# A change to a kernel

A Trainium2 kernel in raw Bass. Each change is traced through the code before it is run; then its result is given, and at the end why.

## The inputs

From the reference program:

~~~python
D_MODEL = 1024
BATCH = 1
SEQ = 512
DEPTH = 4
N_MIXERS = 3
N_MLA_LAYERS = (DEPTH + 2) // 3
N_SWA_LAYERS = (DEPTH + 1) // 3
N_FOX_LAYERS = DEPTH // 3
BLOCK = 128
NEG_INF = -1e30
RMS_EPS = 1e-6
LN_EPS = 1e-5
DEEPNORM_ALPHA = (2 * DEPTH) ** 0.25
DEEPNORM_BETA = (8 * DEPTH) ** -0.25
MLA_HEADS = 16
MLA_NOPE_DIM = 64
MLA_ROPE_DIM = 32
MLA_V_DIM = 64
MLA_Q_RANK = 384
MLA_KV_RANK = 256
ROPE_THETA = 10000.0
MLA_WIDTH = MLA_HEADS * MLA_V_DIM
MLA_IN = MLA_Q_RANK + MLA_KV_RANK + MLA_ROPE_DIM + MLA_WIDTH
SWA_Q_HEADS = 16
SWA_KV_HEADS = 4
SWA_GROUP = SWA_Q_HEADS // SWA_KV_HEADS
SWA_HEAD_DIM = 64
WINDOW = 128
SWA_WIDTH = SWA_Q_HEADS * SWA_HEAD_DIM
SWA_KV_WIDTH = SWA_KV_HEADS * SWA_HEAD_DIM
SWA_IN = 2 * SWA_WIDTH + 2 * SWA_KV_WIDTH
FOX_HEADS = 16
FOX_HEAD_DIM = 64
FOX_WIDTH = FOX_HEADS * FOX_HEAD_DIM
FOX_IN = 4 * FOX_WIDTH + FOX_HEADS
DEPTH_2 = 1
HEAD_DIM = 64
MIX_WIDTH = D_MODEL
GROUP_WIDTH = MIX_WIDTH // 4
CONV_WIDTH = 3
IDX_HEADS = 8
def setup_inputs(seed=0):
    out = dict(first_inputs(seed))
    for name, value in second_inputs(seed + 1).items():
        if name != "x":
            out[name + "_2"] = value
    return out
def setup_inputs(seed=0):
    import zlib
    import numpy as np
    out = dict(_drawn_inputs(seed))
    spreads = {}
    factors = {'mla_q_norm': 8.0, 'mla_kv_norm': 8.0, 'swa_sinks': 7.72, 'g_ple_2': 23.548}
    for name, (base, spread) in spreads.items():
        noise = np.random.default_rng([zlib.crc32(name.encode()), seed]).standard_normal(out[name].shape)
        drawn = base * np.exp(spread * noise) if base else spread * noise
        out[name] = jnp.asarray(drawn.astype(out[name].dtype))
    for name, factor in factors.items():
        out[name] = (out[name] * factor).astype(out[name].dtype)
    return out
~~~

## The kernel

This version passes the check below. Parts that the changes do not touch are left out, as marked.

~~~python
from contextlib import ExitStack
import numpy as np
import concourse.bass as bass
from concourse import mybir
F32 = mybir.dt.float32
F32R = mybir.dt.float32r
I32 = mybir.dt.int32
ALU = mybir.AluOpType
ACT = mybir.ActivationFunctionType
P = 128
S = 512
T = S // P
# ... lines 13 to 19 left out
BIG = 1e32
HD = 64
# ... lines 22 to 35 left out
REL_L = 640
BUCKETS = 32
# ... lines 38 to 46 left out
def plan_units(w):
    units = []
    def tile(name, src, c0, n=P):
        units.append((name, KD, n, [(None, 0, n, reads(src, c0, c0 + n))], 0))
    def values(src, c0):
        for half in range(2):
            units.append(("v", KD // 2, 256, [(None, 0, 256, reads(src[half * 512:(half + 1) * 512, :], c0, c0 + 256))], 0))
# ... lines 54 to 56 left out
    def mla(j):
        w_in, wq, wkv = w["mla_w_in"][j], w["mla_w_q_up"][j], w["mla_w_kv_up"][j]
        for i in range(5):
            tile("c", w_in, i * P)
        units.append(("krope", KD, P, [(None, 0, QH, reads(w_in, QR + KVR - HD, QR + KVR + ROPE))], 1))
        def gate(i):
            tile("gate", w_in, QR + KVR + ROPE + i * P)
        def queries(h):
            units.append(("q_up", QR // P, 2 * P,
                          [(None, i * P, QH, reads(wq, (h + i) * QH, (h + i + 1) * QH)) for i in range(2)], 1))
        for i in MLA_GATES[0]:
            gate(i)
        for g in range(HEADS // GROUP):
            queries(GROUP * g)
            for i in MLA_GATES[1].get(g, ()):
                gate(i)
            loads = []
            for k in range(KVR // P):
                src = wkv[k * P:(k + 1) * P, g * 512:(g + 1) * 512].rearrange("p (h c) -> p h c", c=2 * HD)
                loads += [(k, 0, 256, src[:, :, 0:HD]), (k, 256, 256, src[:, :, HD:2 * HD])]
            units.append(("kv_up", KVR // P, 512, loads, 0))
            queries(GROUP * g + 2)
        rows("out", w["mla_w_out"][j], KD)
    mla(0)
# ... lines 81 to 83 left out
    values(swa, D + 256)
# ... lines 85 to 91 left out
    for g in range(4):
        for i in range(2):
            tile("q", fox, (2 * g + i) * P)
            tile("k", fox, D + (2 * g + i) * P)
            if i == 0:
                values(fox, 2 * D + 256 * g)
# ... lines 98 to 100 left out
    mla(1)
# ... lines 102 to 113 left out
    for base in (dq, cq):
        for i in range(2):
            tile("q", w_in, base + i * P)
            tile("k", w_in, base + 256 + i * P)
            if i == 0:
                values(w_in, base + 512)
# ... lines 120 to 128 left out
def build(nc, w, consts, out):
    units = plan_units(w)
    ctx = ExitStack()
    with ctx:
# ... lines 133 to 140 left out
        V = sb("V", [P, T, 256])
        VV = [V, sb("V_odd", [P, T, 256])]
        G = sb("G", [P, 8, S])
        PB = sb("PB", [P, 4096])
        misc = sb("misc", [P, 1152])
# ... lines 146 to 165 left out
        rel_t = sb("rel_t", [BUCKETS + 1, 8])
        scratch = nc.dram_tensor("rel_scratch", [8, P, REL_L], F32, kind="Internal").ap()
# ... lines 168 to 174 left out
        SB = [PB[:, 0:1280], PB[:, 1280:2560]]
        PT = PB[:, 2560:3840]
        vec = [PB[:, 0:1024], PB[:, 1024:2048]]
        YT = PB[:, 2048:3072]
        HT = PB[:, 3072:4096]
# ... lines 180 to 202 left out
        xt_hi, xt_lo = sem("xt_hi"), sem("xt_lo")
# ... lines 204 to 207 left out
        win_in, tri_in, pool_in, p_in, rel_in, onehot_in, rel_dma = (
            sem(n) for n in ("win_in", "tri_in", "pool_in", "p_in", "rel_in", "onehot_in", "rel_dma"))
# ... lines 210 to 213 left out
        own = sem("own")
# ... lines 215 to 225 left out
        class Count:
            def __init__(self):
# ... lines 228 to 233 left out
                self.xt = 0
# ... lines 235 to 246 left out
            n_fix += 2 * unit[4]
            fix_at.append(n_fix)
        def view(t, u, ring):
            _, nk, ncol, _, _ = units[u]
            return t[:, u % ring, 0:nk * ncol].rearrange("p (k n) -> p k n", k=nk)
        def groups_stored(eng, n):
            for b in range(2):
                if (n + 1 - b) // 2:
                    eng.wait_ge(bank_free[b], (n + 1 - b) // 2)
        class Head:
            def __init__(self, q, k, rows, vb, v, keys, scale, bias, dst, gate=None, sink=None, sel=False, packed=0):
                self.q, self.k, self.rows, self.vb, self.v, self.keys, self.scale = q, k, rows, VV[vb], v, keys, scale
                self.bias, self.dst, self.gate, self.sink, self.sel, self.p0 = bias, dst, gate, sink, sel, packed
                self.window = keys is WINDOW_KEYS
                self.at = [sum(keys[:t]) for t in range(T)]
                self.pn = [256, 256, 256, 128] if self.window else [512, 384, 256, 128]
                self.pt = [0, self.pn[0], self.pn[0] + self.pn[1] + 128, self.pn[0] + self.pn[1]]
            def score(self, b, t):
                return SB[b][:, self.at[t]:self.at[t] + self.keys[t]]
            def tiles(self, j):
                return range(j, min(j + 2, T) if self.window else T)
        def causal(h):
            return lambda t: zmask[:, S - CAUSAL_KEYS[t]:S]
        def o_mla(i):
            return (OTh, OTl, 5 + i) if i < 3 else (XTh, XTl, i)
        def mla_heads():
            return [Head(i % 4, 4 + i % 4, QH, i // 4 % 2, i % 4 * HD, CAUSAL_KEYS, MLA_SCALE, causal(i),
                         (*o_mla(i // 2), HD * (i % 2)), gate=i // 2) for i in range(HEADS)]
        def swa_heads():
            return [Head(i % 4, 4 + i // 4, HD, 0, i // 4 * HD, WINDOW_KEYS, SCALE,
                         lambda t, i=i: misc[:, 256 + 256 * (i % 2) + (128 if t == 0 else 0):512 + 256 * (i % 2)],
                         (OTh, OTl, i // 2, HD * (i % 2)), gate=i // 2, sink=i)
                    for i in range(HEADS)]
        def fox_heads():
            return [Head(i % 4, 4 + i % 4, HD + 2, i // 4 % 2, i % 4 * HD, CAUSAL_KEYS, SCALE, causal(i),
                         (OTh, OTl, i // 2, HD * (i % 2)), gate=i // 2) for i in range(HEADS)]
        def rel_heads():
            return [Head(i % 4, 4 + i % 4, HD, i // 4, i % 4 * HD, CAUSAL_KEYS, SCALE,
                         lambda t, h=(i + 4) % 8: G[:, h, S - CAUSAL_KEYS[t]:S],
                         (OTh, OTl, (6, 4)[i // 4] + i % 4 // 2, HD * (i % 2)), sel=i >= 4) for i in range(8)]
        SEL = [None, misc[:, 0:256], misc[:, 256:640], misc[:, 640:1152]]
        WORK = SEL
        RELU = [PB[:, 896:1408], PB[:, 1408:1920]]
        CONV_A, CONV_H, CONV_Y = PB[:, 1920:2432], PB[:, 2446:2960], PB[:, 2976:3488]
        POOL_B = [PB[:, 1920:2448], PB[:, 2448:2976], PB[:, 2976:3504]]
        POOL_W = [PB[:, 3840 + P * c:3840 + P * (c + 1)] for c in range(2)]
# ... lines 293 to 299 stand in the diff
        Y3 = V[:, :, :].rearrange("p a b -> p (a b)")
        V2 = V[:, :, :].rearrange("p (c a) b -> p c (a b)", c=2)
        ff_dst = [(QKh, QKl, m) if m < 8 else (OTh, OTl, m - 8) for m in range(KF_A)]
        ff_dst += [(QKh, QKl, m) for m in range(KF - KF_A)]
        CONSTANTS = [(zmask[:, :], consts["zmask"]),
                     (sink[:, :], w["swa_sinks"][0].partition_broadcast(P)),
                     (bf[:, :], w["fox_b_f"]), (pool_s[:, :], w["pool_scale_2"]), (rel_t[0:BUCKETS, :], w["rel_bias_2"]),
                     (conv_w[:, :, :], w["conv_w_2"]), (qg[:, :, 0:3], w["mla_q_norm"]), (qg[:, :, 3:5], w["mla_kv_norm"])]
        N_CST = 16 * len(CONSTANTS)
        @block.tensor
        def _(pe):
            c = Count()
            def three(o, ah, al, bh, bl, first, last):
                nc.tensor.matmul(o, ah, bh, start=first, stop=False, skip_group_check=True)
                nc.tensor.matmul(o, ah, bl, start=False, stop=False, skip_group_check=True)
                return nc.tensor.matmul(o, al, bh, start=False, stop=last, skip_group_check=True)
            def unit(name):
                assert units[c.u][0] == name, (name, units[c.u][0])
                pe.wait_ge(lo_done, c.u + 1)
                h, l = view(w_hi, c.u, RING), view(w_lo, c.u, RING)
                c.u += 1
                return h, l
            def begin():
                if c.g >= 2:
                    pe.wait_ge(bank_free[c.g % 2], c.g // 2)
                return bank[PROJ + c.g % 2]
            def end(mm):
                mm.then_inc(grp, 1)
                c.g += 1
            def released():
                gone.append((grp, c.g))
            def tile(name, n0=0, src=(XTh, XTl)):
                h, l = unit(name)
                o = begin()
                nk, m = h.shape[1], h.shape[2]
                for k in range(nk):
                    mm = three(o[0:m, 0:S - n0], h[:, k, :], l[:, k, :], src[0][:, k, n0:S], src[1][:, k, n0:S],
                               k == 0, k == nk - 1)
                end(mm)
                released()
            ready, ready_v = {}, {}
            def head_tile(name, *heads):
                tile(name)
                for h in heads:
                    ready[c.head + h] = c.g
            def values(head=0):
                parts = [unit("v"), unit("v")]
                for half in range(2):
                    o = begin()
                    for t in (2 * half, 2 * half + 1):
                        ts = slice(t * P, (t + 1) * P)
                        for k in range(KD):
                            h, l = parts[k // 4]
                            mm = three(o[:, 256 * (t % 2):256 * (t % 2) + 256], XTh[:, k, ts], XTl[:, k, ts],
                                       h[:, k % 4, :], l[:, k % 4, :], k == 0, k == KD - 1)
                    end(mm)
                released()
                released()
                ready_v[c.head + head] = c.g
# ... lines 359 to 420 left out
            def out_rows(name, n, src, first=True, last=True, turned=None, lag=1):
# ... lines 422 to 445 left out
                pe.wait_ge(xt_lo, c.xt)
            def turn_tile(t, src, ready=None):
# ... lines 448 to 452 left out
                for half in range(2):
# ... lines 454 to 458 left out
                    c.xt += 1
            def of(*tiles):
                return lambda k, ts: (tiles[0][:, k, ts], tiles[1][:, k, ts])
            def mla(j):
# ... lines 463 to 467 left out
                for t in range(T):
                    for n, (lo, hi) in enumerate(((0, 3), (3, 5))):
                        for k in range(lo, hi):
                            mm = nc.tensor.matmul(o[:, T * n + t:T * n + t + 1],
                                                  PB[:, S * k + t * P:S * k + (t + 1) * P], ones[:, 0:1],
# ... lines 473 to 488 left out
                    for i in range(2):
                        o = begin()
                        for k in range(3):
                            mm = three(o[:, :], h[:, k, i * P:(i + 1) * P], l[:, k, i * P:(i + 1) * P],
                                       OTh[:, k, :], OTl[:, k, :], k == 0, k == 2)
                        end(mm)
                    released()
                    ready[c.head + h0] = c.g
                def keys_values(h0):
                    h, l = unit("kv_up")
                    for pair in range(2):
                        o = begin()
                        for k in range(2):
                            mm = three(o[:, :], h[:, k, pair * P:(pair + 1) * P], l[:, k, pair * P:(pair + 1) * P],
                                       OTh[:, 3 + k, :], OTl[:, 3 + k, :], k == 0, k == 1)
                        end(mm)
                    for half in range(2):
                        o = begin()
                        for t in (2 * half, 2 * half + 1):
                            ts = slice(t * P, (t + 1) * P)
                            for k in range(2):
                                mm = three(o[:, 256 * (t % 2):256 * (t % 2) + 256], OTh[:, 3 + k, ts], OTl[:, 3 + k, ts],
                                           h[:, k, 256:512], l[:, k, 256:512], k == 0, k == 1)
                        end(mm)
                    released()
                    ready[c.head + h0] = ready_v[c.head + h0] = c.g
                def between(i):
                    g, step = i // GROUP + 1, i % GROUP
                    if g == GROUP:
                        return
                    if step == 0:
                        queries(GROUP * g)
                    if step < len(MLA_GATES[1].get(g, ())):
                        tile("gate")
                    if step == 2:
                        keys_values(GROUP * g)
                    if step == 3:
                        queries(GROUP * g + 2)
                queries(0)
                keys_values(0)
                queries(2)
                pe.wait_ge(kr_done, 6 * (j + 1))
                attention(mla_heads(), between)
                out_rows("out", KD, lambda k, ts: tuple(part[:, o_mla(k)[2], ts] for part in o_mla(k)[:2]), turned=(lambda t: HT) if j else (lambda t: x_tok[:, t, :]),
                         lag=2 if j else 1)
            pe.wait_ge(ident_in, 16)
# ... lines 535 to 540 stand in the diff
            for n in range(2):
# ... lines 542 to 551 stand in the diff
                        head_tile("q", i + GROUP, i + GROUP + 1)
                    else:
                        tile("gate")
            for i in range(GROUP):
                between(i - GROUP)
            attention(swa_heads(), between)
            out_rows("out", KD, of(OTh, OTl), turned=lambda t: x_tok[:, t, :])
            tile("f")
            o = begin()
            pe.wait_ge(fx, 1)
            for t in range(T):
                mm = nc.tensor.transpose(o[:, HEADS * t:HEADS * (t + 1)], FL[:, t * P:(t + 1) * P], ident[0:HEADS, 0:HEADS])
            end(mm)
            o = begin()
            groups_stored(pe, c.g)
            pe.wait_ge(tri_in, 16)
            for t in range(T):
                mm = nc.tensor.matmul(o[0:HEADS, t * P:S], FT[:, t, :], TRI[:, 0:S - t * P], start=(t == 0), stop=(t == T - 1),
                                      skip_group_check=True)
            end(mm)
            def between(i):
                if i < HEADS - GROUP:
                    h, step = i + GROUP, i % GROUP
                    if step % 2 == 0:
                        head_tile("q", h, h + 1)
                        head_tile("k", h, h + 1)
                    elif step == 1:
                        values(h - 1)
                    else:
                        tile("gate")
                        tile("gate")
            for i in range(GROUP):
                between(i - GROUP)
            attention(fox_heads(), between)
            out_rows("out", KD, of(OTh, OTl), turned=lambda t: x_tok[:, t, :])
            mla(1)
            tile("ik")
            h, l = unit("iw")
            o = begin()
            for t in range(1, T):
                for k in range(KD):
                    ts = slice(t * P, (t + 1) * P)
                    mm = three(o[:, IDX_HEADS * (t - 1):IDX_HEADS * t], XTh[:, k, ts], XTl[:, k, ts],
                               h[:, k, :], l[:, k, :], k == 0, k == KD - 1)
            end(mm)
            released()
# ... lines 598 to 621 left out
            def between(i):
                if i < GROUP:
# ... lines 624 to 627 left out
                    elif step == 1:
                        values(h - 1)
# ... lines 630 to 643 left out
            for cc in range(2):
                o = begin()
                pe.wait_ge(p_in, 16)
                for t in range(T):
                    mm = nc.tensor.transpose(o[:, t * P:(t + 1) * P], misc[:, 256 * t + cc * P:256 * t + (cc + 1) * P], ident[:, :])
# ... lines 649 to 678 left out
        def _(sp):
            sp.dma_start(ident[:, :], consts["ident"]).then_inc(ident_in, 16)
# ... lines 681 to 699 left out
        def _(act):
# ... lines 701 to 713 left out
            def advance(n=1):
                for _ in range(n):
                    if not c.early:
                        split(c.u + LEAD)
                    c.early = False
                    c.u += 1
# ... lines 720 to 733 left out
            def pair(slot):
                o = group()
                hi(QKh[0:HD, slot, :], o[0:HD, :])
                hi(QKh[0:HD, slot + 1, :], o[HD:P, :])
# ... lines 738 to 745 left out
            def values(half, vb=0):
                o = group()
                stored(nc.scalar.activation(VV[vb][:, 2 * half:2 * half + 2, :], o[:, :].rearrange("p (t n) -> p t n", t=2), ACT.Copy))
            def value_units(vb=0):
                advance()
                for half in range(2):
                    values(half, vb)
                advance()
# ... lines 754 to 804 left out
            def turned_tile(t):
                ts = slice(t * P, (t + 1) * P)
                for half in range(2):
                    act.wait_ge(xt_done, c.xt + 1)
                    c.xt += 1
# ... lines 810 to 812 left out
            def layer_tail():
                advance(KD - LEAD)
# ... lines 815 to 819 left out
                advance(LEAD)
                turned_tile(T - 1)
            def deviation(parts, ready=None):
                if ready:
                    act.wait_ge(*ready)
                for lo, n, src, scale, e in parts:
                    ins = nc.scalar.activation(dev[:, c.dev % 4, lo:lo + n], src, ACT.Sqrt, bias=eps[:, e:e + 1], scale=scale)
                ins.then_inc(dev_done, 1)
                c.dev += 1
            def rms(src):
                act.wait_ge(dev_done, c.dev)
                nc.scalar.activation(G[:, 0:2, :].rearrange("p a b -> p (a b)"), src, ACT.Square, accum_out=sqs[:, 0:1])\
                    .then_inc(own, 1)
                c.own += 1
                deviation([(0, 1, sqs[:, 0:1], 1.0 / D, 0)], (own, c.own))
            def x_squares(t):
                act.wait_ge(x_new, c.sq + 1)
                c.sq += 1
                rms(x_tok[:, t, :])
            def y_squares(t, last_saved):
                if last_saved and t == T - 1:
                    act.wait_ge(y_sum, 1)
                    src = YT
                else:
                    act.wait_ge(y_done, c.tile + 1)
                    src = banks[:, 2 * t:2 * t + 2, :].rearrange("p a b -> p (a b)")
                c.tile += 1
                rms(src)
            def ln_deviation():
                c.ln += 1
                deviation([(0, 1, mv[:, 1:2], 1.0, 1)], (ln_var, c.ln))
            def normed_tail(n, y=True, last_saved=False):
                advance(n - LEAD)
                for t in range(T + 2):
                    if t < T:
                        if y:
                            y_squares(t, last_saved)
                        else:
                            ln_deviation()
                    if 0 < t <= T:
                        x_squares(t - 1)
                    if t == T + 1:
                        advance(LEAD)
                    if t >= 2:
                        turned_tile(t - 2)
                if not y:
                    c.tile += T
            def mla(j):
# ... lines 868 to 875 stand in the diff
                rotary(group(), 4, nope=False)
                for s in range(3):
                    if s == 0:
                        act.wait_ge(g_hi, c.hi)
                    nc.scalar.activation(QKh[HD:QH, 5 + s, :], QKh[HD:QH, 4, :].bitcast(F32), ACT.Copy).then_inc(kr_done, 1)
                o = group()
                deviation([(0, T, o[:, 0:T], 1.0 / QR, 0), (T, T, o[:, T:2 * T], 1.0 / KVR, 0)])
                for i in MLA_GATES[0][:2]:
                    advance()
                    gate(i)
                c.g += 2
                for i in range(5):
                    act.wait_ge(c_tmp, 5 * j + i + 1)
                    nc.scalar.activation(OTh[:, i, :], G[:, i, :], ACT.Copy).then_inc(c_hi, 1)
                advance()
                gate(MLA_GATES[0][2])
                act.wait_ge(c_lo, 5 * (j + 1))
                advance()
                gate(MLA_GATES[0][3])
                def queries(h):
                    slots_free(h - 3)
                    advance()
                    for i in range(2):
                        rotary(group(), (h + i) % GROUP)
                def keys_values(h):
                    slots_free(h - 1)
                    advance()
                    for p2 in range(2):
                        pair(4 + 2 * p2)
                    for half in range(2):
                        values(half, h // GROUP % 2)
                def between(i):
                    g, step = i // GROUP + 1, i % GROUP
                    if g == GROUP:
                        return
                    if step == 0:
                        queries(GROUP * g)
                    gates = MLA_GATES[1].get(g, ())
                    if step < len(gates):
                        advance()
                        gate(gates[step])
                    if step == 2:
                        keys_values(GROUP * g)
                    if step == 3:
                        queries(GROUP * g + 2)
                queries(0)
                keys_values(0)
                queries(2)
                attention(mla_heads(), between)
                vectors(3 * j, w["ln_g"][3 * j], w["ln_b"][3 * j], *([w["g_mix_pre_2"][0]] if j else []))
                if j:
                    normed_tail(KD, y=False)
                else:
                    layer_tail()
            for t in range(T):
                turned_tile(t)
# ... lines 932 to 950 stand in the diff
                    if i % 2 == 0:
                        slots_free(i + 1)
                        pair((i + GROUP) % GROUP)
                    else:
                        gate((i + GROUP) // 2)
            for i in range(GROUP):
                between(i - GROUP)
            attention(swa_heads(), between)
            vectors(1, w["ln_g"][1], w["ln_b"][1])
            layer_tail()
            act.wait_ge(xt_lo, c.xt)
            act.dma_start(misc[HD:P, 0:S], consts["rope"]).then_inc(rope_in[1], 16)
            act.dma_start(TRI, consts["tri"]).then_inc(tri_in, 16)
            advance()
            o = group()
            act.wait_ge(cst, N_CST)
            stored(nc.scalar.activation(FZ, o[0:HEADS, :], ACT.Identity, bias=bf[:, 0:1]))
            groups_stored(act, c.g)
            nc.scalar.activation(FA, FZ, ACT.Abs).then_inc(own, 1)
            act.wait_ge(own, c.own + 1)
            nc.scalar.activation(FE, FA, ACT.Exp, scale=-1.0).then_inc(own, 1)
            act.wait_ge(own, c.own + 2)
            nc.scalar.activation(FA, FE, ACT.Ln, bias=1.0).then_inc(own, 1)
            c.own += 3
            o = group()
            stored(nc.scalar.activation(FT, o[:, 0:T * HEADS].rearrange("p (t h) -> p t h", t=T), ACT.Copy))
            o = group()
            hi(OTh[0:HEADS, 7, :], o[0:HEADS, :], scale=1.0 / SCALE)
            hi(OTh[0:HEADS, 6, :], o[0:HEADS, :], scale=-1.0 / SCALE)
            def gate_rows(g, p):
                h, n = GROUP * g + 2 * p, 2 if g else GROUP
                for dst, src in ((QKh[64:65, 2 * p:2 * p + n, :], OTh[h:h + n, 7, :]),
                                 (QKl[64:65, 2 * p:2 * p + n, :], OTl[h:h + n, 7, :]),
                                 (QKh[65:66, 4 + 2 * p:4 + 2 * p + n, :], OTh[h:h + n, 6, :]),
                                 (QKl[65:66, 4 + 2 * p:4 + 2 * p + n, :], OTl[h:h + n, 6, :])):
                    act.dma_start(dst.bitcast(F32), src.bitcast(F32)).then_inc(aug_in[p], 16)
            groups_stored(act, c.g)
            act.wait_ge(fx_m, 2)
            act.wait_ge(g_hi, c.hi)
            gate_rows(0, 0)
            for dst, src in ((QKh, OTh[32:36, 7, :]), (QKl, OTl[32:36, 7, :])):
                act.dma_start(dst[65:66, 0:4, :].bitcast(F32), src.bitcast(F32)).then_inc(aug_in[0], 16)
                act.dma_start(dst[64:65, 4:8, :].bitcast(F32), src.bitcast(F32)).then_inc(aug_in[0], 16)
            def between(i):
                if i < HEADS - GROUP:
                    h, step = i + GROUP, i % GROUP
                    if step % 2 == 0:
                        slots_free(i + 1)
                        if i >= 0:
                            gate_rows(h // GROUP, step // 2)
                        for slot in (step, 4 + step):
                            advance()
                            pair(slot)
                    elif step == 1:
                        value_units(h // GROUP % 2)
                    else:
                        for n in (h // 2 - 1, h // 2):
                            advance()
                            gate(n)
# ... lines 1010 to 1014 left out
            mla(1)
            act.wait_ge(xt_lo, c.xt)
            act.dma_start(V2, consts["counts"]).then_inc(pool_in, 16)
            nc.scalar.activation(PB[:, 3840:4096], zmask[:, 0:256], ACT.Copy).then_inc(own, 1)
# ... lines 1019 to 1023 left out
            for h in range(8):
                src = scratch[h].rearrange("q l -> (q l)")[P - 1:P - 1 + P * (REL_L - 1)]
                act.dma_start(G[:, h, :], src.rearrange("(q l) -> q l", l=REL_L - 1)[:, 0:S]).then_inc(rel_in, 16)
            advance()
            hi(QKh[:, 4, :], group()[:, :])
            advance()
            stored(nc.scalar.activation(iw_t[:, :, :], group()[:, 0:3 * IDX_HEADS].rearrange("p (t h) -> p t h", t=3), ACT.Copy))
            for i in range(4):
                advance()
# ... lines 1033 to 1042 left out
            for cc in range(2):
                advance()
                stored(nc.scalar.activation(CONV_A, group()[:, :], ACT.Copy))
                advance()
                c.g += 1
                advance()
                c.g += 1
                from_tmp(OTh[:, cc, :])
            for cc in range(2):
                advance()
# ... lines 1053 to 1057 left out
            def between(i):
                if i < GROUP:
                    h, step = i + GROUP, i % GROUP
                    if step % 2 == 0:
                        slots_free(i + 1)
                        for slot in (step, 4 + step):
                            advance()
                            pair(slot)
                    elif step == 1:
                        value_units(h // GROUP % 2)
# ... lines 1068 to 1071 left out
            act.dma_start(misc[:, 0:D].rearrange("p (t n) -> p t n", t=T),
                          w["p_2"][0, 0].rearrange("(t p) n -> p t n", p=P)).then_inc(p_in, 16)
            normed_tail(KD)
            for lo, hi_m in ((0, KF_A), (KF_A, KF)):
                for m in range(lo, hi_m):
                    advance()
                    stored(nc.scalar.activation(SG[m % 2], group()[:, :], ACT.Silu))
                    advance()
# ... lines 1080 to 1082 left out
                if lo == 0:
                    advance(hi_m)
# ... lines 1085 to 1091 left out
            advance(KD + 2)
# ... lines 1093 to 1098 left out
        def _(dve):
# ... lines 1100 to 1114 left out
            def pair(slot):
                o = group()
                lo(QKl[0:HD, slot, :], o[0:HD, :], QKh[0:HD, slot, :])
                stored(lo(QKl[0:HD, slot + 1, :], o[HD:P, :], QKh[0:HD, slot + 1, :]))
# ... lines 1119 to 1121 left out
            def rotate(i):
                o = group()
                ra, rb = ROT[i][:, 0:S], ROT[i][:, S:2 * S]
                nc.vector.tensor_tensor(ra, o[HD:QH, :], misc[HD:QH, 0:S], ALU.mult)
                link(nc.vector.tensor_tensor(rb, o[QH:P, :], misc[QH:P, 0:S], ALU.mult))
# ... lines 1127 to 1142 left out
            def attention(heads, between=None):
                a0 = c.head
                def maxima(i):
# ... lines 1146 to 1149 left out
                    if hd.window:
                        slope = 2.0 ** (-8.0 * (hd.sink + 1) / HEADS)
                        link(nc.vector.tensor_scalar(misc[:, 256 + 256 * (i % 2):512 + 256 * (i % 2)], misc[:, 0:256],
# ... lines 1153 to 1214 left out
            def low(t):
                ts = slice(t * P, (t + 1) * P)
                for half in range(2):
                    dve.wait_ge(xt_hi, c.xt + 1)
                    c.xt += 1
                    ks = slice(4 * half, 4 * half + 4)
                    nc.vector.tensor_tensor(XTl[:, ks, ts], bank[2 * t + half][:, :].rearrange("p (k n) -> p k n", k=4),
                                            XTh[:, ks, ts].bitcast(F32), ALU.subtract).then_inc(xt_lo, 1)
# ... lines 1223 to 1242 left out
            def ln_tail(i):
                xt0[0] = c.xt
# ... lines 1245 to 1266 left out
            def rms_tail(n, last_saved=False):
                xt0[0] = c.xt
# ... lines 1269 to 1284 left out
            def mla(j):
# ... lines 1286 to 1297 left out
                for i in MLA_GATES[0][:2]:
                    gate(i)
                for i0, n in ((0, 3), (3, 2)):
                    o = group()
                    for i in range(i0, i0 + n):
                        ins = nc.vector.scalar_tensor_tensor(G[:, i, :], G[:, i, :], qg[:, j, i:i + 1], o[:, :],
                                                             ALU.mult, ALU.mult)
                        ins.then_inc(c_tmp, 1)
                    dve.wait_ge(c_tmp, 5 * j + i0 + n)
                    stored(nc.vector.memset(nt[:, :], 0.0))
                for i in range(5):
                    dve.wait_ge(c_hi, 5 * j + i + 1)
                    nc.vector.tensor_tensor(OTl[:, i, :], G[:, i, :], OTh[:, i, :].bitcast(F32), ALU.subtract).then_inc(c_lo, 1)
                for i in MLA_GATES[0][2:]:
                    gate(i)
                def queries(h):
                    slots_free(h - 3)
                    groups_stored(dve, c.g)
                    outs = [rotate(0), rotate(1)]
                    for i in range(2):
                        rotated(*outs[i], (h + i) % GROUP)
                def keys_values(h):
                    slots_free(h - 1)
                    for p2 in range(2):
                        pair(4 + 2 * p2)
                    c.g += 2
                def between(i):
                    g, step = i // GROUP + 1, i % GROUP
                    if g == GROUP:
                        return
                    if step == 0:
                        queries(GROUP * g)
                    gates = MLA_GATES[1].get(g, ())
                    if step < len(gates):
                        gate(gates[step])
                    if step == 2:
                        keys_values(GROUP * g)
                    if step == 3:
                        queries(GROUP * g + 2)
                queries(0)
                keys_values(0)
                queries(2)
                attention(mla_heads(), between)
                ln_tail(3 * j)
            for t in range(T):
                low(t)
# ... lines 1344 to 1354 stand in the diff
                    if i % 2 == 0:
                        slots_free(i + 1)
                        pair((i + GROUP) % GROUP)
                    else:
                        gate((i + GROUP) // 2)
            for i in range(GROUP):
                between(i - GROUP)
            attention(swa_heads(), between)
            ln_tail(1)
            c.g += 1
            nc.vector.memset(OTh[32:64, 7, :].bitcast(F32), 1.0).then_inc(fx_m, 1)
            nc.vector.memset(OTl[32:64, 7, :].bitcast(F32), 0.0).then_inc(fx_m, 1)
            dve.wait_ge(own, 3)
            nc.vector.scalar_tensor_tensor(FL, FZ, 0.0, FA, ALU.min, ALU.subtract).then_inc(fx, 1)
            c.g += 1
            o = group()
            c.hi += 2
            dve.wait_ge(g_hi, c.hi)
            for ch, s in ((7, 1.0 / SCALE), (6, -1.0 / SCALE)):
                ins = nc.vector.scalar_tensor_tensor(OTl[0:HEADS, ch, :], o[0:HEADS, :], s, OTh[0:HEADS, ch, :].bitcast(F32),
                                                     ALU.mult, ALU.subtract)
            stored(ins)
            def between(i):
                if i < HEADS - GROUP:
                    step = i % GROUP
                    if step % 2 == 0:
                        slots_free(i + 1)
                        for slot in (step, 4 + step):
                            pair(slot)
                    elif step == 1:
                        c.g += 2
                    else:
                        gate((i + GROUP) // 2 - 1)
                        gate((i + GROUP) // 2)
            for i in range(GROUP):
                between(i - GROUP)
            attention(fox_heads(), between)
            ln_tail(2)
            mla(1)
            o = group()
            stored(lo(QKl[:, 4, :], o[:, :], QKh[:, 4, :]))
            c.g += 1
            for i in range(4):
                o = group()
                stored(lo(QKl[:, i, 0:S - P], o[:, 0:S - P], QKh[:, i, 0:S - P]))
            groups_stored(dve, c.g)
# ... lines 1401 to 1421 left out
            nc.vector.memset(PB[:, 2446:2448], 0.0)
# ... lines 1423 to 1467 left out
            def between(i):
                if i < GROUP:
                    step = i % GROUP
                    if step % 2 == 0:
                        slots_free(i + 1)
                        for slot in (step, 4 + step):
                            pair(slot)
                            top(3)
                    elif step == 1:
                        c.g += 2
                        top(4)
                    if i == GROUP - 2:
                        top(48)
                        link(nc.vector.tensor_scalar(misc[:, :], misc[:, :], TAKEN / 2, NEG, ALU.is_gt, ALU.mult))
                    elif i >= 0:
                        top(3)
            for i in range(GROUP):
                between(i - GROUP)
            attention(rel_heads(), between)
            rms_tail(4)
            for lo_m, hi_m in ((0, KF_A), (KF_A, KF)):
                for m in range(lo_m, hi_m):
                    c.g += 1
                    o = group()
                    groups_stored(dve, c.g - 1)
                    h, l, ch = ff_dst[m]
                    nc.vector.tensor_tensor(otmp[:, :], o[:, :], SG[m % 2], ALU.mult).then_inc(g_tmp, 1)
                    stored(lo(l[:, ch, :], otmp[:, :], h[:, ch, :]))
            dve.wait_ge(y3, 2)
            rms_tail(5, last_saved=True)
            for cc in range(2):
                o = group()
                stored(lo(QKl[:, cc, :], o[:, :], QKh[:, cc, :]))
            for t in range(T):
                dve.wait_ge(ple_sg, t + 1)
                if t:
                    dve.wait_ge(fin, t)
                dve.wait_ge(y_done, c.tile + min(2 * t + 3, 2 * T))
                for half in range(2):
                    hs = slice(half * S, half * S + S)
                    ins = nc.vector.tensor_tensor(YT[:, hs], bank[2 * t + half][:, :], G[:, 2 * t + half, :], ALU.mult)
                link(ins)
                nc.vector.tensor_tensor(x_tok[:, t, :], x_tok[:, t, :], YT, ALU.add).then_inc(fin, 1)
        @block.gpsimd
        def _(pool):
            for dst, src in CONSTANTS:
                pool.dma_start(dst, src).then_inc(cst, 16)
            pool.memset(eps[:, 0:1], RMS_EPS)
            pool.memset(eps[:, 1:2], LN_EPS)
# ... lines 1517 to 1523 stand in the diff
                    _, nk, ncol, _, _ = units[u]
                    pool.wait_ge(raw_in[u % RAW], raw_at[u])
                    v = w_raw[:, u % RAW, 0:nk * ncol].rearrange("p (a n) -> p a n", n=P)
                    pool.tensor_copy(v[:, :, QH:QH + 16], v[:, :, HD + 16:QH]).then_inc(fixed, 1)
                    pool.tensor_copy(v[:, :, QH + 16:P], v[:, :, HD:HD + 16]).then_inc(fixed, 1)
            pool.wait_ge(pool_cst, 2)
            fix(0)
            for u in range(NU):
                fix(u + 1)
                pool.wait_ge(hi_done, u + 1)
                pool.tensor_tensor(view(w_lo, u, RING), view(w_raw, u, RAW), view(w_hi, u, RING).bitcast(F32),
                                   ALU.subtract).then_inc(lo_done, 1)
_INS = ["x", "ln_g", "ln_b", "mla_w_in", "mla_q_norm", "mla_w_q_up", "mla_kv_norm", "mla_w_kv_up", "mla_w_out",
        "swa_w_in", "swa_sinks", "swa_w_out", "fox_w_in", "fox_b_f", "fox_w_out", "p_2", "rel_bias_2", "g_mix_pre_2",
        "w_in_2", "conv_w_2", "pool_w_2", "pool_scale_2", "w_out_2", "g_mix_post_2", "g_ffn_pre_2", "w_gate_up_2",
        "w_down_2", "g_ffn_post_2", "g_ple_2", "w_ple_gate_2", "w_ple_proj_2"]
def tables():
    f = np.float32
    q, k = np.arange(P)[:, None], np.arange(P)[None, :]
    zmask = np.zeros((P, S), f)
    zmask[:, S - P:] = np.where(k <= q, f(0), f(NEG))
    tri = np.ones((P, S), f)
    tri[:, 0:P] = (k >= q).astype(f)
    inv = f(10000.0) ** (-np.arange(0, ROPE, 2, dtype=f) / f(ROPE))
    ang = (np.arange(S, dtype=f)[:, None] * inv[None, :]).T.astype(f)
    cos, sin = np.cos(ang).astype(f), np.sin(ang).astype(f)
    rope = np.concatenate([cos, cos, -sin, sin])
    dist = q + P - np.arange(2 * P)[None, :]
    window = np.where((dist >= 0) & (dist < P), dist, BIG).astype(f)
    counts = np.zeros((P, 2, S), f)
    for i, n in enumerate((2, 4, 8, 16)):
        counts[HD * (i % 2):HD * (i % 2) + HD, i // 2, :] = f(1) / np.minimum(np.arange(S) + 1, n).astype(f)
    d = S - 1 - np.arange(REL_L)
    exact = BUCKETS // 2
    large = exact + (np.log(np.maximum(d, 1).astype(f) / f(exact)) / f(np.log(P / exact)) * f(BUCKETS - exact)).astype(np.int32)
    bucket = np.where(d < exact, np.maximum(d, 0), np.minimum(large, BUCKETS - 1))
    onehot = np.zeros((BUCKETS + 1, REL_L), f)
    onehot[bucket[d >= 0], np.nonzero(d >= 0)[0]] = 1.0
    onehot[BUCKETS, d < 0] = NEG
    return {"ident": np.eye(P, dtype=f), "zmask": zmask, "tri": tri, "rope": rope, "window": window, "counts": counts,
            "onehot": onehot}
def kernel(**inputs):
    cols = {n: np.asarray(inputs[n]) for n in ("mla_q_norm", "mla_kv_norm", "fox_b_f", "pool_scale_2", "rel_bias_2", "conv_w_2")}
    inputs = dict(inputs)
    inputs["mla_q_norm"] = cols["mla_q_norm"].reshape(2, 3, P).transpose(2, 0, 1)
    inputs["mla_kv_norm"] = cols["mla_kv_norm"].reshape(2, 2, P).transpose(2, 0, 1)
# ... lines 1570 to 1576 left out
    arrays, w, consts = {}, {}, {}
    for group, names in ((w, {n: inputs[n] for n in _INS}), (consts, tables())):
# ... lines 1579 to 1583 left out
    build(nc, w, consts, out)
    r = _run(nc, [arrays], core_ids=[0])
    return r.results[0]["out_dram"]
~~~

## The check

Each version is built for the chip and then run in the instruction-level simulator with its race detector on. The run must end, and the outputs must be finite and agree with the reference within bounds. A version can fail by a data race, a semaphore race, a deadlock, NaN or inf, wrong values, a read of memory that it has not written, or a refusal by the build. The simulator fills memory that was never written with NaN and refuses most reads of bytes that still belong to an earlier tile. The race detector takes semaphore waits and drains, with what follows from them, as order. Queue order serves between TensorE's matmuls and transposes, except in the row-tile case below; on another engine it does not order a compute instruction's write after an earlier compute instruction's read, whatever the distance. It also counts as data races, when nothing orders them, two engines on one PSUM bank and 32-partition quadrant, reads included; two matmuls from different row tiles of one tiling mode into one bank and quadrant; and two Pool instructions in which different Q7 cores both read or both write the same 16 partitions, the cores being counted from each operand's start partition. A wait on an engine's compute instruction covers its earlier compute instructions. Most reads of SBUF or PSUM bytes last written under another tensor's name are refused, padding included.

## Change 1, to the kernel above

~~~diff
--- before.py
+++ after.py
@@ -293,7 +293,7 @@
         FZ, FA, FE, FL = (PB[0:HEADS, S * i:S * (i + 1)] for i in range(4))
         FT = PB[:, 2048:2048 + T * HEADS].rearrange("p (t h) -> p t h", t=T)
         TRI = PB[:, 3584:4096]
-        REL_1H, REL_V = PB[0:BUCKETS + 1, 3072:3712], PB[0:8, 2048:2688]
+        REL_1H, REL_V = VV[1][0:BUCKETS + 1, :, :].rearrange("p a b -> p (a b)")[:, 0:REL_L], VV[1][HD:HD + 8, :, :].rearrange("p a b -> p (a b)")[:, 0:REL_L]
         ROT = [misc[ROPE * i:ROPE * (i + 1), 0:2 * S] for i in range(2)]
         DIAG = PB[:, 2560:3584].rearrange("p (a n) -> p a n", n=P)
         SG = [PB[:, 0:512], PB[:, 512:1024]]
@@ -535,6 +535,10 @@
             for t in range(T):
                 turn_tile(t, lambda t: x_tok[:, t, :], (x_in[t], 16))
             pe.wait_ge(xt_lo, c.xt)
+            mla(0)
+            for i in range(2):
+                tile("k")
+            values()
             pe.wait_ge(onehot_in, 16)
             pe.wait_ge(cst, N_CST)
             pe.wait_ge(pool_cst, 2)
@@ -542,10 +546,6 @@
                 o = begin()
                 nn = 512 if n == 0 else REL_L - 512
                 end(nc.tensor.matmul(o[0:8, 0:nn], rel_t[:, :], REL_1H[:, n * 512:n * 512 + nn], start=True, stop=True))
-            mla(0)
-            for i in range(2):
-                tile("k")
-            values()
             def between(i):
                 if i < HEADS - GROUP:
                     if i % 2 == 0:
@@ -868,8 +868,6 @@
                 for i in range(5):
                     advance()
                     o = group()
-                    if i == 4 and j == 0:
-                        act.wait_ge(rel_dma, 16)
                     nc.scalar.activation(PB[:, S * i:S * (i + 1)], o[:, :], ACT.Square).then_inc(sq_done, 1)
                     stored(nc.scalar.activation(G[:, i, :], o[:, :], ACT.Copy))
                 advance()
@@ -932,19 +930,20 @@
             for u in range(LEAD):
                 split(u)
             act.wait_ge(pool_cst, 2)
+            mla(0)
+            act.wait_ge(xt_lo, c.xt)
+            act.dma_start(misc[:, 0:256], consts["window"]).then_inc(win_in, 16)
+            act.dma_start(REL_1H, consts["onehot"]).then_inc(onehot_in, 16)
+            for i in range(2):
+                advance()
+                pair(4 + 2 * i)
+            value_units()
             for n in range(2):
                 o = group()
                 nn = 512 if n == 0 else REL_L - 512
                 stored(nc.scalar.activation(REL_V[:, n * 512:n * 512 + nn], o[0:8, 0:nn], ACT.Copy, scale=1.0 / SCALE))
             groups_stored(act, c.g)
             act.dma_start(scratch, REL_V[:, None, 0:REL_L].to_broadcast([8, P, REL_L])).then_inc(rel_dma, 16)
-            mla(0)
-            act.wait_ge(xt_lo, c.xt)
-            act.dma_start(misc[:, 0:256], consts["window"]).then_inc(win_in, 16)
-            for i in range(2):
-                advance()
-                pair(4 + 2 * i)
-            value_units()
             def between(i):
                 if i < HEADS - GROUP:
                     advance()
@@ -1344,11 +1343,10 @@
             dve.wait_ge(cst, N_CST)
             dve.wait_ge(ident_in, 16)
             nc.vector.tensor_scalar(nsink[:, :], sink[:, :], -1.0, None, ALU.mult)
-            c.g += 2
             mla(0)
             for i in range(2):
                 pair(4 + 2 * i)
-            c.g += 2
+            c.g += 4
             dve.wait_ge(win_in, 16)
             def between(i):
                 if i < HEADS - GROUP:
@@ -1517,7 +1515,6 @@
             pool.memset(ones[:, :], 1.0).then_inc(pool_cst, 1)
             pool.wait_ge(pool_cst, 1)
             pool.memset(rel_t[BUCKETS:BUCKETS + 1, :], 1.0).then_inc(pool_cst, 1)
-            pool.dma_start(REL_1H, consts["onehot"]).then_inc(onehot_in, 16)
             pool.dma_start(misc[HD:P, 0:S], consts["rope"]).then_inc(rope_in[0], 16)
             def fix(u):
                 if u < NU and units[u][4]:
~~~

### Trace

1. The hunks in order:
 - REL_1H and REL_V move from PB to V_odd: partitions 0:33 and 64:72, columns 0:640 of 1024.
 - PE's onehot/cst/pool_cst waits and two rel matmul groups move behind `mla(0)`, two "k" tiles and `values()`.
 - ACT's `act.wait_ge(rel_dma, 16)` in `mla` goes.
 - ACT's rel block moves behind `value_units()`; the onehot DMA moves to ACT after the xt_lo wait.
 - DVE's group skips go from 2 plus 2 to 4 at the later point.
 - Pool's onehot DMA goes.

2. Shapes. V_odd is [P, 4, 256], 1024 elements a row, so `[:, 0:REL_L]` fits. The matmul takes rel_t and REL_1H both from partition 0, 33 rows. The copy reads PSUM 0:8 and writes 64:72, both quadrant starts; `pair` likewise moves data between 64 and 0. The row ranges 0:33 and 64:72 are disjoint. No space grows. Closed.

3. Group counts. PE after `mla(0)`: two "k" groups, two value groups, two rel groups. ACT: `pair(4)`, `pair(6)`, two from `value_units()`, two rel. DVE: two pairs, then `c.g += 4`. All advance by 6, and units are consumed in the same order, as the rel groups use none. PE waits `onehot_in` 16; ACT issued that DMA before its first `pair`. No cycle.

4. Does PE now read `ones` in `mla(0)` before its pool_cst wait? ACT keeps `act.wait_ge(pool_cst, 2)` before `mla(0)`. Also, every `unit` waits lo_done, which Pool increments only after `pool.wait_ge(pool_cst, 2)`. The memset of `ones` is before that. PE's unit waits for the "c" tiles precede the `ones` matmul. Closed. rel_t keeps its cst and pool_cst waits before its matmul.

5. Does the onehot DMA overwrite V_odd under mla(0)'s readers? Heads 4–7 and 12–15 have `i // 4 % 2` = 1, so PE reads V_odd up to head 15. The DMA follows `act.wait_ge(xt_lo, c.xt)`. DVE raises xt_lo after xt_hi, ACT raises that after xt_done, and PE's transposes for it come after attention. A wait on a PE instruction covers earlier ones, so the reads are done. ACT's own value writes are before those reads. Closed.

6. Between the DMA and the rel matmuls, who else writes V_odd? `value_units()` has vb=0, so V only. The REL_V writes are `stored`, and `groups_stored(act, c.g)` precedes the scratch DMA. So that DMA reads finished data.

7. What orders later writes after the scratch DMA's read of REL_V? It increments rel_dma by 16. The only printed wait on rel_dma was the one in `mla`, at `i == 4 and j == 0`, and it is deleted. It sat before the PB[2048:2560] overwrite, which was the old REL_V. Next writers of V_odd[64:72]:
 - swa: `swa_heads` uses vb 0, and its loop has no value write.
 - fox, `between(i - GROUP)` with i=1: i=-3, h=1, step 1, `value_units(1 // 4 % 2)` = V, not V_odd.
 - fox, i=1 in attention: h=5, `value_units(1)`, whose `values(half, 1)` writes `VV[1][:, 2 * half:2 * half + 2, :]` on all 128 partitions. half=0 covers columns 0:512, and half=1 covers 512:1024. Both meet REL_V's 0:640.

8. Could another semaphore supply the order? The fox value writes wait for PE groups, bank stores and V_odd's readers; none of these waits is on rel_dma. ACT issuing the DMA earlier is only issue order. The Trainium skill's DMA page says DMAs run on separate engines and that the completion semaphore is the ordering available. The swa layer in between is long in time, but it has no wait on rel_dma. The omitted pieces between are shared helpers and middles of blocks; none is printed as waiting on rel_dma. So no wait on rel_dma orders an ACT write against a DMA read.

9. The scratch consumer. After `mla(1)`, ACT issues eight DMAs from `scratch[h]` into G. Their read needs the scratch write landed. Formerly the wait in `mla(0)` gave this on the same queue. Lines 1019 to 1023 just ahead are left out, so a wait there cannot be excluded; none is printed. Such a wait would come after fox's V_odd writes in any case, so step 7 stands.

10. Values. The bucket table and onehot are unchanged, and the DMA would usually finish before the fox layer, so numbers would likely be right. The detector judges by waits, not time.

11. Weighing: groups, partitions and the PE/V_odd handover close. The deleted rel_dma wait likely leaves REL_V's DMA read unordered with fox's `value_units(1)` write, met first and on every schedule; the scratch DRAM pair follows as a probable second. The forecast is a data race.

Verdict before the run: it fails with a data race (chance of passing: 7 in 100).

### Result

The version failed with a semaphore race.

~~~text
SemaphoreRace: The program ends on core 0 but no engine of the core is ordered after these semaphore increments. Wait for each on core 0 before the program ends (a plain Pool drain also waits for Pool's own DMAs):
  semaphore $148 rel_dma: Activation (I-11056) (incremented it to 16)
~~~

## Trying a fix

Step 7 already found the deleted `act.wait_ge(rel_dma, 16)`; the message names that semaphore, $148, raised to 16 by Activation's scratch DMA, I-11056. ACT gets the wait back before fox's `value_units(1)`; placed there, it also precedes step 9's `scratch[h]` reads.

~~~diff
--- before.py
+++ after.py
@@ -959,4 +959,5 @@
             layer_tail()
             act.wait_ge(xt_lo, c.xt)
+            act.wait_ge(rel_dma, 16)
             act.dma_start(misc[HD:P, 0:S], consts["rope"]).then_inc(rope_in[1], 16)
             act.dma_start(TRI, consts["tri"]).then_inc(tri_in, 16)
~~~

The single increment to 16 is now waited for on ACT, ahead of its own V_odd writes in fox and its eight reads of `scratch`. The DMA was issued before swa attention and needs nothing later, so no cycle arises, and no group or unit count moves. What remains is a fault that the first message hid, in the V_odd handover or a left-out helper; steps 2 to 6 make that unlikely. Chance of passing: 90 in 100.

The patched version passed the check.

The pass confirms that the restored wait covers the increment, and that no fault the check looks for lay behind it. It is a cure: ACT learns that the DMA is complete before it overwrites V_odd and reads `scratch`; the patched version was not run on a chip. The DMA may still run beside swa attention. The wait holds ACT's rope and TRI DMAs too, which this fault does not need; it could stand later, just before the fox loop.

## Why change 1 failed

The rule comes from the message: some engine of the core must be ordered after each DMA's semaphore increment before the program ends, whether or not a later access needs it.

Before the change, the wait in `mla(0)` at `i == 4 and j == 0` covered the increment and the reuse of PB.

On a chip, the Trainium skill's DMA page says that a DMA reading what another wrote needs the completion wait. A wrong value is unlikely after so much intervening work, and was not run.

The trace in hindsight. Step 7 found the deleted wait, but steps 8 and 11 followed only its memory consequences and never asked what becomes of an increment with no wait. The check lists a semaphore race as a failure of its own, beside a data race. Searching the printed code for `rel_dma` after the diff leaves its declaration and `.then_inc(rel_dma, 16)`, with no wait, which points to that class.

Step 11's "met first and on every schedule" was assumed. The message names no data race and comes when the program ends, so the detector did not report the V_odd pair of step 7. Step 9 left open a wait ahead of the G loads; the message rules out one that covers this increment. In the patched version the one ACT wait precedes both the V_odd writes in fox and the `scratch` reads. The counts in step 3 and the order in step 6 hold.

To carry over. When a change deletes a wait, list every remaining wait on that semaphore: if a DMA still increments it, none is left, and nothing else orders an engine after the increment (as a plain Pool drain does for Pool's own DMAs), the increment is itself a semaphore race under this check, besides any buffer reuse it leaves open.
